# A change to a kernel

A Trainium2 kernel in raw Bass. Each change is traced through the code before it is run; then its result is given, and at the end why.

## The inputs

From the reference program:

~~~python
D_MODEL = 1024
BATCH = 1
SEQ = 512
DEPTH = 2
N_META = 16
N_A_LAYERS = DEPTH // 2
N_B_LAYERS = DEPTH - N_A_LAYERS
CONV_WIDTH = 31
HEAD_DIM = 64
N_HEADS = D_MODEL // HEAD_DIM
N_KV_HEADS = 4
Q_PER_KV = N_HEADS // N_KV_HEADS
WINDOW = 128
BLOCK = 128
D_FF = -(-8 * D_MODEL // (3 * 256)) * 256
NORM_EPS = 1e-6
NEG_INF = -1e30
kernel_name = "yoco_conformer_swa_sink_hybrid"
_drawn_inputs = setup_inputs
def setup_inputs(seed: int = 0) -> dict:
    key = jax.random.key(seed)
    ks = jax.random.split(key, 21)
    out_scale = (2 * DEPTH) ** -0.5
    kvd = 2 * N_KV_HEADS * HEAD_DIM
    qd = N_HEADS * HEAD_DIM
    def nrm(k, shape, scale):
        return jax.random.normal(k, shape, jnp.float32) * scale
    def gain(k, shape):
        return 1.0 + nrm(k, shape, 0.02)
    return {
        "x": nrm(ks[0], (BATCH, SEQ, D_MODEL), 1.0),
        "meta_tokens": nrm(ks[1], (N_META, D_MODEL), 1.0),
        "norm_mix": gain(ks[2], (DEPTH, D_MODEL)),
        "norm_ffn": gain(ks[3], (DEPTH, D_MODEL)),
        "conv_w_in": nrm(ks[4], (N_A_LAYERS, D_MODEL, 2 * D_MODEL), D_MODEL ** -0.5),
        "conv_b_in": nrm(ks[5], (N_A_LAYERS, 2 * D_MODEL), 0.02),
        "conv_dw": nrm(ks[6], (N_A_LAYERS, CONV_WIDTH, D_MODEL), CONV_WIDTH ** -0.5),
        "conv_ln_g": gain(ks[7], (N_A_LAYERS, D_MODEL)),
        "conv_ln_b": nrm(ks[8], (N_A_LAYERS, D_MODEL), 0.02),
        "conv_w_out": nrm(ks[9], (N_A_LAYERS, D_MODEL, D_MODEL), D_MODEL ** -0.5 * out_scale),
        "conv_b_out": nrm(ks[10], (N_A_LAYERS, D_MODEL), 0.02),
        "kv_norm": gain(ks[11], (D_MODEL,)),
        "w_kv": nrm(ks[12], (D_MODEL, kvd), D_MODEL ** -0.5),
        "k_norm": gain(ks[13], (HEAD_DIM,)),
        "w_q": nrm(ks[14], (N_B_LAYERS, D_MODEL, qd), D_MODEL ** -0.5),
        "q_norm": gain(ks[15], (N_B_LAYERS, HEAD_DIM)),
        "attn_sinks": nrm(ks[16], (N_B_LAYERS, N_HEADS), 0.5),
        "w_o": nrm(ks[17], (N_B_LAYERS, qd, D_MODEL), qd ** -0.5 * out_scale),
        "ffn_w_gate": nrm(ks[18], (DEPTH, D_MODEL, D_FF), D_MODEL ** -0.5),
        "ffn_w_up": nrm(ks[19], (DEPTH, D_MODEL, D_FF), D_MODEL ** -0.5),
        "ffn_w_down": nrm(ks[20], (DEPTH, D_FF, D_MODEL), D_FF ** -0.5 * out_scale),
    }
def setup_inputs(seed=0):
    import zlib
    import numpy as np
    out = dict(_drawn_inputs(seed))
    spreads = {}
    factors = {'norm_mix': 7.891,
     'norm_ffn': 5.262,
     'conv_b_in': 7.614,
     'conv_ln_g': 7.497,
     'conv_ln_b': 8.0,
     'kv_norm': 8.0,
     'k_norm': 8.0,
     'q_norm': 8.0,
     'attn_sinks': 8.0}
    for name, (base, spread) in spreads.items():
        noise = np.random.default_rng([zlib.crc32(name.encode()), seed]).standard_normal(out[name].shape)
        drawn = base * np.exp(spread * noise) if base else spread * noise
        out[name] = __import__('jax').numpy.asarray(drawn.astype(out[name].dtype))
    for name, factor in factors.items():
        out[name] = (out[name] * factor).astype(out[name].dtype)
    return out
~~~

## The kernel

This version passes the check below. Parts that the changes do not touch are left out, as marked.

~~~python
from contextlib import ExitStack
import concourse.bass as bass
from concourse import mybir
F32 = mybir.dt.float32
F32R = mybir.dt.float32r
ACT = mybir.ActivationFunctionType
ALU = mybir.AluOpType
AX_X = mybir.AxisListType.X
P = 128
EPS = 1e-6
# ... lines 11 to 17 stand in the diff
                 conv_w_out, conv_b_out, kv_norm, w_kv, k_norm, w_q, q_norm, attn_sinks, w_o,
                 ffn_w_gate, ffn_w_up, ffn_w_down, out):
    _, SEQ, D = x.shape
    META = meta_tokens.shape[0]
    T = META + SEQ
    KT = D // P
    HALF = T // 2
# ... lines 25 to 31 stand in the diff
    PER = HEADS // GROUPS
    PAIRS = GROUPS // 2
    KV = GROUPS * DH
    FT = ffn_w_gate.shape[2] // P
    FH = [12, FT - 12]
    PARTS = [6, 5]
    assert (D, T, DH, TILES, GROUPS, PER, FT) == (1024, 528, 64, 4, 4, 4, 22)
    q = 0
    Q_IN = q; q += 2 * KT // SLOTS
# ... lines 41 to 59 left out
            O_O = o; o += KT
        for s in range(2):
            O_GU[L][s] = o; o += 2 * FH[s]
            O_DN[L][s] = o; o += KT
    G0 = [[0, FH[0]], [FT, FT + FH[0]]]
    R_MIX0, R_MEAN, R_VAR, R_FFN0, R_MIX1, R_FFN1 = range(6)
# ... lines 66 to 72 stand in the diff
    at = 0
    for name, n in (("mix0", KT), ("mix1", KT), ("ffn0", KT), ("ffn1", KT), ("b_in", 2 * KT), ("ln_g", KT),
                    ("ln_b", KT), ("b_out", KT), ("kv", KT)):
        rows[name] = at
        at += n
    NROWS = at
    units = [(a, b, i) for a in range(PAIRS) for b in range(2) for i in range(TILES)]
# ... lines 80 to 86 left out
    WINDOW_AT = [0, 0, P, 2 * P + META]
# ... lines 88 to 91 left out
    with ctx:
        def sb(name, shape, dt, where=ctx):
            return where.enter_context(nc.sbuf_tensor(name, shape, dt))
        def sem(name):
            return ctx.enter_context(nc.semaphore(name))
        h = sb("h", [P, KT, T], F32)
        act_hi = sb("act_hi", [P, KT, T], F32R)
# ... lines 99 to 102 left out
        tmp = sb("tmp", [P, 4, T], F32)
        sq = sb("sq", [P, 2, T], F32)
        acc = sb("acc", [P, T], F32)
        rb = sb("rb", [P, T], F32)
        ident = sb("ident", [P, P], F32)
# ... lines 108 to 116 left out
        rms_tok = sb("rms_tok", [P, 1 + TILES], F32)
        rk = sb("rk", [P, 5, (1 + TILES) * GROUPS], F32)
        rq = sb("rq", [P, 5, 2 * PER * TILES], F32)
        rqs = sb("rqs", [P, PAIRS, PER, TILES, 2], F32)
        smx = sb("smx", [P, BUFS, 8, PER], F32)
        sden = sb("sden", [P, BUFS, PER], F32)
        with ExitStack() as region:
            conv = sb("conv", [P, KT, T], F32, region)
            dw = sb("dw", [P, KT, 32], F32, region)
            dw_hi = sb("dw_hi", [P, KT, 32], F32R, region)
            dw_lo = sb("dw_lo", [P, KT, 32], F32R, region)
            apad = sb("apad", [P, PAD + T], F32, region)
            with ExitStack() as early:
                x_tok = sb("x_tok", [P, TILES, D], F32, early)
                meta_tok = sb("meta_tok", [META, D], F32, early)
                par_rows = sb("par_rows", [NROWS, P], F32, early)
                dw_rows = sb("dw_rows", [TAPS, D], F32, early)
            with ExitStack() as early:
                a_hi = sb("a_hi", [P, 2, PAD + T], F32R, early)
# ... lines 136 to 141 stand in the diff
            ln_lo = sb("ln_lo", [P, KT, T], F32R, region)
        with ExitStack() as region:
            hid_hi = sb("hid_hi", [P, FH[0], T], F32R, region)
            hid_lo = sb("hid_lo", [P, FH[0], T], F32R, region)
        with ExitStack() as region:
            q1 = sb("q1", [P, PER, SEQ], F32, region)
            kt = sb("kt", [P, PAIRS, KEYS], F32, region)
            v_hi = sb("v_hi", [P, 1 + TILES, KV], F32R, region)
            v_lo = sb("v_lo", [P, 1 + TILES, KV], F32R, region)
            with ExitStack() as early:
                q0 = sb("q0", [P, PER, SEQ], F32, early)
            o1_lo = sb("o1_lo", [P, PER, SEQ], F32R, region)
            with ExitStack() as early:
                kx = sb("kx", [P, 1 + TILES, KV], F32, early)
                kva_hi = sb("kva_hi", [P, 3, KT, P], F32R, early)
                kva_lo = sb("kva_lo", [P, 3, KT, P], F32R, early)
                kva = sb("kva", [P, 3, KT, P], F32, early)
# ... lines 159 to 164 left out
        ps = ctx.enter_context(nc.psum_tensor("ps", [P, 8, 512], F32))
        par_in, sink_in, dwr_in = sem("par_in"), sem("sink_in"), sem("dwr_in")
        x_in = [sem(f"x_in{i}") for i in range(1 + TILES)]
        landed = [sem(f"landed{c}") for c in range(SLOTS)]
        landed2 = [sem(f"landed_second_half{c}") for c in range(SLOTS)]
        hi_done, lo_done, used = sem("w_hi_done"), sem("w_lo_done"), sem("w_used")
        consts, zeroed = sem("consts"), sem("acc_zeroed")
        turned, turned_out = sem("turned"), sem("turned_out")
        dw_split = sem("dw_split")
        sq_done, acc_added = sem("sq_done"), sem("acc_added")
        ahi_done, alo_done = sem("act_hi_done"), sem("act_lo_done")
        st_ready, st_step, st_root = sem("st_ready"), sem("st_step"), sem("st_root")
        var_summed, tok_ready, tok_done = sem("var_summed"), sem("rms_tok_ready"), sem("rms_tok_done")
# ... lines 178 to 184 stand in the diff
                                                     sem("hid_lo_done"))
        kva_done, kvahi_done, kvalo_done, kv_ready = sem("kva_done"), sem("kva_hi"), sem("kva_lo"), sem("kv_ready")
        vhi_done, kx_done, ksq_done, k_step, k_sqrt = (sem("v_hi_done"), sem("kx_done"), sem("ksq_done"),
                                                      sem("k_step"), sem("k_sqrt"))
        kt_ready, kt_done = sem("kt_ready"), sem("kt_done")
        q_out, qsq_done, qss_ready = sem("q_out"), sem("qsq_done"), sem("q_sums")
        rq_step, rq_sqrt = sem("rq_step"), sem("rq_sqrt")
        s_ready, s_read, m_step, p_exp, p_step, p_norm = (sem("s_ready"), sem("s_read"), sem("m_step"), sem("p_exp"),
                                                         sem("p_step"), sem("p_norm"))
        pt_ready, ptm_done, pthi_done, ptlo_done, pv_ready = (sem("pt_ready"), sem("pt_meta_done"), sem("pt_hi_done"),
                                                             sem("pt_lo_done"), sem("pv_ready"))
        ohi_done, olo_done = sem("o_hi_done"), sem("o_lo_done")
        outT_ready, out_sb, out_sent = sem("out_turned"), sem("out_copied"), [sem("out_sent0"), sem("out_sent1")]
        v_low, gqk_done = sem("v_low_done"), sem("gqk_done")
# ... lines 199 to 204 stand in the diff
        def slot_bank(o):
            return 2 * (o % 2)
        def pair_view(bank, cols=None):
            return ps[:, bank:bank + 2, 0:HALF]
        def two(ap):
            return ap.rearrange("p (b n) -> p b n", b=2)
        def quad_loop(eng, start, count, body):
            body(start, True)
            if count > 1:
                with eng.Fori(start + 1, start + count) as qd:
                    body(qd, False)
# ... lines 216 to 227 left out
        def _(sp):
# ... lines 229 to 233 left out
            def load(qd, c, src, k):
                if not (isinstance(qd, int) and qd == 0):
                    sp.wait_ge(lo_done, n_of(qd, c) - SLOTS + 1)
                sp.dma_start(raw[:, c, 0:k * P].rearrange("p (k n) -> p k n", k=k), src).then_inc(landed[c], 16)
            w_in = conv_w_in[0].rearrange("(k p) n -> p k n", p=P)
            def conv_in(qd, first):
                for c in range(SLOTS):
                    ct = (qd - Q_IN) * 2 + c // 2
                    col = col_of(ct + (KT if c % 2 == 0 else 0))
                    load(qd, c, w_in[:, :, bass.ds(col, P)], KT)
# ... lines 244 to 266 left out
            def load_q(a):
                for r in range(PER):
                    sp.wait_ge(lo_done, n_of((Q_Q0, Q_Q1)[a], r) - SLOTS + 1)
                    dst = raw[:, r, :].rearrange("p (k n) -> p k n", k=KT)
# ... lines 271 to 281 left out
            for m in range(KT):
                c = m % 4
                sp.wait_ge(lo_done, n_of(Q_O + m // 4, c) - SLOTS + 1)
                for b in range(2):
                    for a in range(PAIRS):
                        dst = raw[b * DH:(b + 1) * DH, c, a * PER * P:(a + 1) * PER * P]
# ... lines 288 to 292 left out
        def _(act):
# ... lines 294 to 303 left out
            def hi(qd, c):
# ... lines 305 to 315 left out
                act.activation(w_hi[:, c, :], raw[:, c, :], ACT.Copy).then_inc(hi_done, 1)
            def square(r, k, src, ready, count):
                act.wait_ge(ready, count)
                if k >= 2 and r == R_VAR:
                    act.wait_ge(var_summed, k - 1)
                elif k >= 2:
                    act.wait_ge(acc_added, ADDED[r] + k - 1)
                return act.activation(sq[:, k % 2, :], src, ACT.Square).then_inc(sq_done, 1)
            def prep(r, k, gain, ready, count):
                square(r, k, h[:, k, :], ready, count)
                act.activation(act_hi[:, k, :], h[:, k, :], ACT.Copy,
                               scale=par[:, rows[gain] + k:rows[gain] + k + 1]).then_inc(ahi_done, 1)
            def stat_root(r):
                act.wait_ge(st_step, steps_before(r) + 1)
                act.activation(tmp[:, 3, :], tmp[:, 2, :], ACT.Ln).then_inc(st_root, 1)
                act.wait_ge(st_root, 2 * roots_before(r) + 1)
                act.activation(rb[:, :], tmp[:, 3, :], ACT.Exp, scale=-0.5).then_inc(st_root, 1)
            for c in range(LAG_HI):
                hi(0, c)
            act.wait_ge(turned_out, 2)
            act.activation(dw_hi[:, :, 0:TAPS], dw[:, :, 0:TAPS], ACT.Copy).then_inc(dw_split, 1)
            act.wait_ge(turned_out, 2 + 1 + 2 * TILES)
            for k in range(KT):
# ... lines 339 to 350 stand in the diff
                    act.activation(tmp[:, 1, :], tmp[:, 0, :], ACT.Sigmoid,
# ... lines 352 to 361 stand in the diff
            for k in range(KT):
                act.wait_ge(ln_mul, k + 1)
                if k >= 2:
                    act.wait_ge(lnlo_done, k - 1)
                act.activation(tmp[:, k % 2, :], conv[:, k, :], ACT.Silu,
                               scale=par[:, rows["ln_g"] + k:rows["ln_g"] + k + 1],
                               bias=par[:, rows["ln_b"] + k:rows["ln_b"] + k + 1]).then_inc(ln_silu, 1)
                act.wait_ge(ln_silu, k + 1)
                act.activation(ln_hi[:, k, :], tmp[:, k % 2, :], ACT.Copy).then_inc(lnhi_done, 1)
            for m in range(KT):
                hi(Q_CO, m + LAG_HI)
                prep(R_FFN0, m, "ffn0", slot_free, O_CO + m + 1)
            stat_root(R_FFN0)
            def ffn(L, s, gain, round_):
                N = T if L == 0 else SEQ
                def hid_hi_of(qd, e):
# ... lines 378 to 380 left out
                    act.activation(hid_hi[:, bass.ds(fi, 1), 0:N], tmp[:, 3:4, 0:N], ACT.Copy)\
                       .then_inc(hidhi_done, 1)
                def gu(qd, first):
                    for e in range(2):
# ... lines 385 to 390 left out
                        act.activation(tmp[:, 1, 0:N], tmp[:, 0, 0:N], ACT.Silu).then_inc(silu_done, 1)
# ... lines 392 to 396 left out
                def dn(qd, first):
                    for e in range(2):
# ... lines 399 to 401 left out
                        if s == 1 and L == 0:
                            act.wait_ge(slot_free, O_DN[L][s] + m + 1)
                            if not (first):
                                act.wait_ge(acc_added, ADDED[round_] + m - 1)
                            act.activation(sq[:, e, :], h[:, bass.ds(m, 1), :].rearrange("p a t -> p (a t)"),
                                           ACT.Square).then_inc(sq_done, 1)
                            act.activation(act_hi[:, bass.ds(m, 1), :], h[:, bass.ds(m, 1), :], ACT.Copy,
                                           scale=par[:, bass.ds(rows[gain] + m, 1)]).then_inc(ahi_done, 1)
                        if s == 1 and L == 1 and not (first and e == 0):
                            send(qd, e - 1, first)
                def send(qd, e, first):
# ... lines 413 to 417 left out
                    act.activation(tmp[:, 2 + z, 0:SEQ], ps[:, 4 + z, :], ACT.Copy).then_inc(out_sb, 1)
# ... lines 419 to 433 left out
            def q_tile(j):
# ... lines 435 to 437 left out
                act.activation(sq[:, j % 2, 0:SEQ], q_of(j // PER)[:, j % PER, :], ACT.Square).then_inc(qsq_done, 1)
            def kv_high(t):
# ... lines 440 to 442 left out
                act.activation(kva_hi[:, t % 3], kva[:, t % 3], ACT.Copy).then_inc(kvahi_done, 1)
            def v_high(t):
# ... lines 445 to 450 left out
                act.activation(v_hi[:, t, :], ps[:, 4 + t % 3, KV:2 * KV], ACT.Copy,
                               scale=rms_tok[:, t:t + 1]).then_inc(vhi_done, 1)
# ... lines 453 to 473 left out
            act.wait_ge(kx_done, 1 + TILES)
            act.activation(tmp2k, kx[:, :, :].rearrange("p t n -> p (t n)"), ACT.Square).then_inc(ksq_done, 1)
# ... lines 476 to 480 left out
            def exps(u):
# ... lines 482 to 484 left out
                for r in range(PER):
                    act.activation(s_sb[:, w, r, 0:n], s_sb[:, w, r, 0:n], ACT.Exp, bias=smx[:, w, 3, r:r + 1],
                                   scale=rqs[:, a, r, i, b:b + 1], accum_out=smx[:, w, 6, r:r + 1]).then_inc(p_exp, 1)
                act.activation(smx[:, w, 5, :], smx[:, w, 4, :], ACT.Exp).then_inc(p_exp, 1)
            def pt_high(u):
# ... lines 490 to 493 left out
                act.activation(pt_hi[:, u % 2, 1, :], ps[:, 5, :], ACT.Copy).then_inc(pthi_done, 1)
                if i > 0:
                    act.activation(pt_hi[:, u % 2, 0, :], ps[:, 4, :], ACT.Copy).then_inc(pthi_done, 1)
                act.activation(sq[0:META, u % 2, 0:PER * P], ps[0:META, 6, :], ACT.Copy).then_inc(ptm_done, 1)
            def o_high(u):
# ... lines 499 to 501 left out
                act.activation((o0_hi, o1_hi)[a][rowsel, :, i * P:(i + 1) * P],
                               ps[rowsel, 7, :].rearrange("p (r n) -> p r n", r=PER), ACT.Copy).then_inc(ohi_done, 1)
# ... lines 504 to 527 left out
        def _(pool):
            pool.memset(ident[:, :], 0.0).then_inc(consts, 1)
# ... lines 530 to 533 left out
            pool.memset(apad[:, 0:PAD], 0.0).then_inc(consts, 1)
            pool.wait_ge(consts, 6)
            pool.affine_select(out=ident[:, :], in_=ident[:, :], compare_op=ALU.not_equal, fill=1.0, base=0,
# ... lines 537 to 542 left out
            for m_, at_ in ((mask_a, 0), (mask_b, META)):
                pool.affine_select(out=m_[:, at_:at_ + P], in_=m_[:, at_:at_ + P], compare_op=ALU.is_ge, fill=NEG,
                                   base=-1, pattern=[[1, P]], channel_multiplier=-1).then_inc(consts, 1)
            for m_, at_ in ((mask_a, P + META), (mask_b, META + P)):
                pool.affine_select(out=m_[:, at_:at_ + P], in_=m_[:, at_:at_ + P], compare_op=ALU.is_ge, fill=NEG,
                                   base=0, pattern=[[-1, P]], channel_multiplier=1).then_inc(consts, 1)
            def lo(qd, c):
                qd, c = (qd + c // SLOTS, c % SLOTS)
                if isinstance(qd, int) and qd >= QUADS:
                    return
                pool.wait_ge(hi_done, n_of(qd, c) + 1)
# ... lines 554 to 593 stand in the diff
                add_square(R_FFN0, m)
            zero(R_MIX1)
            def ffn(L, s, round_):
                N = T if L == 0 else SEQ
                def gu(qd, first):
                    for e in range(2):
                        fi = (qd - Q_GU[L][s]) * 2 + e
                        g = G0[L][s] + fi
                        lo(qd, 2 * e + LAG_LO)
                        lo(qd, 2 * e + 1 + LAG_LO)
                        pool.wait_ge(silu_done, g + 1)
                        pool.wait_ge(slot_free, O_GU[L][s] + 2 * fi + 2)
                        if not (isinstance(g, int) and g == 0):
                            pool.wait_ge(hidlo_done, g)
                        pool.tensor_tensor(tmp[:, 3, 0:N], tmp[:, 1, 0:N], tmp[:, 2, 0:N], ALU.mult)\
                            .then_inc(p_done, 1)
                quad_loop(pool, Q_GU[L][s], FH[s] // 2, gu)
                def dn(qd, first):
                    for e in range(2):
                        m = (qd - Q_DN[L][s]) * 2 + e
                        lo(qd, 2 * e + LAG_LO)
                        lo(qd, 2 * e + 1 + LAG_LO)
                        if L == 0 and s == 1:
                            add(round_, m, sq[:, e, :], sq_done, 8 * SQ0[round_] + m + 1)
# ... lines 618 to 643 left out
        def _(dve):
            dve.wait_ge(turned, 1)
            dve.tensor_copy(par[:, :], ps[:, 4, 0:NROWS]).then_inc(turned_out, 1)
            dve.wait_ge(turned, 2)
            dve.tensor_copy(dw[:, :, 0:TAPS], ps[:, 5, 0:KT * 32].rearrange("p (k w) -> p k w", w=32)[:, :, 0:TAPS])\
               .then_inc(turned_out, 1)
            dve.wait_ge(turned, 3)
            dve.tensor_copy(h[:, :, 0:META], ps[:, 0, 0:KT * META].rearrange("p (k n) -> p k n", k=KT))\
               .then_inc(turned_out, 1)
            for g in range(2 * TILES):
                i, kh = g // 2, g % 2
                dve.wait_ge(turned, 4 + g)
                dve.tensor_copy(h[:, 4 * kh:4 * kh + 4, META + i * P:META + (i + 1) * P],
                                ps[:, (g + 1) % 4, :].rearrange("p (k n) -> p k n", k=4)).then_inc(turned_out, 1)
            dve.wait_ge(dw_split, 1)
            dve.tensor_tensor(dw_lo[:, :, 0:TAPS], dw[:, :, 0:TAPS], dw_hi[:, :, 0:TAPS].bitcast(F32), ALU.subtract)\
               .then_inc(dw_split, 1)
# ... lines 661 to 666 left out
            def newton(s, step, base, sqrt_sem, sqrt_count, ms, sd, r, t, res, last=None):
# ... lines 668 to 670 left out
                dve.tensor_tensor(t, r, r, ALU.mult).then_inc(step, 1)
                dve.wait_ge(step, base + 2)
                dve.tensor_tensor(t, t, ms, ALU.mult).then_inc(step, 1)
                dve.wait_ge(step, base + 3)
                dve.tensor_scalar(t, t, -0.5, 1.5, ALU.mult, ALU.add).then_inc(step, 1)
                dve.wait_ge(step, base + 4)
                dve.tensor_tensor(res, r, t, ALU.mult).then_inc(step, 1)
            def stats(r):
                b0 = steps_before(r)
                ms, sd = tmp[:, 2, :], tmp[:, 3, :]
                dve.wait_ge(st_ready, r + 1)
                dve.tensor_scalar(two(ms), pair_view(SUM_BANK[r]), 1.0 / D, EPS, ALU.mult, ALU.add)\
                   .then_inc(st_step, 1)
                dve.wait_ge(st_root, 2 * roots_before(r) + 2)
                dve.tensor_tensor(sd, ms, rb[:, :], ALU.mult).then_inc(st_step, 1)
                dve.wait_ge(st_step, b0 + 2)
                dve.scalar_tensor_tensor(out=sd, in0=sd, scalar=-0.5, in1=rb[:, :], op0=ALU.mult, op1=ALU.mult)\
                   .then_inc(st_step, 1)
                dve.wait_ge(st_step, b0 + 3)
                dve.scalar_tensor_tensor(out=rb[:, :], in0=sd, scalar=1.5, in1=rb[:, :], op0=ALU.add, op1=ALU.mult)\
                   .then_inc(st_step, 1)
# ... lines 692 to 698 stand in the diff
                for e in range(2):
                    ct = (qd - Q_IN) * 2 + e
                    prime = first and e == 0
                    dve.wait_ge(used, 2 * ct + 1)
                    if not prime:
                        dve.wait_ge(sig_done, ct)
                    dve.tensor_tensor(two(tmp[:, 0, :]), pair_view(6 if first and e == 1 else 0), rb2, ALU.mult)\
                       .then_inc(slot_free, 1)
                    dve.wait_ge(used, 2 * ct + 2)
                    if not prime:
                        dve.wait_ge(a_done, ct)
                    dve.tensor_tensor(two(tmp[:, 2, :]), pair_view(2), rb2, ALU.mult).then_inc(slot_free, 1)
# ... lines 711 to 717 stand in the diff
                    dve.wait_ge(a_done, ct + 1)
                    def tap(w):
# ... lines 720 to 725 stand in the diff
                            dve.scalar_tensor_tensor(out=dst[:, :], in0=apad[:, w:w + T], scalar=tapw,
                                                     in1=dst[:, :], op0=ALU.mult, op1=ALU.add).then_inc(tap_done, 1)
                    for w in range(4):
                        tap(w)
                    dve.wait_ge(cahi_done, ct + 1)
                    dve.tensor_tensor(a_lo[:, e, :], apad[:, :], a_hi[:, e, :].bitcast(F32), ALU.subtract)\
                       .then_inc(calo_done, 1)
                    for w in range(4, DVE_TAPS):
                        tap(w)
                    dve.wait_ge(taps_pe, ct + 1)
# ... lines 736 to 743 stand in the diff
            for k in range(KT):
                dve.scalar_tensor_tensor(out=two(conv[:, k, :]), in0=pair_view(6), scalar=-1.0 / D,
                                         in1=two(conv[:, k, :]), op0=ALU.mult, op1=ALU.add).then_inc(cc_done, 1)
            dve.wait_ge(cc_done, KT)
            stats(R_VAR)
            def ln_low(k):
                dve.wait_ge(lnhi_done, k + 1)
                dve.tensor_tensor(ln_lo[:, k, :], tmp[:, k % 2, :], ln_hi[:, k, :].bitcast(F32), ALU.subtract)\
                   .then_inc(lnlo_done, 1)
            for k in range(KT):
                dve.tensor_tensor(conv[:, k, :], conv[:, k, :], rb[:, :], ALU.mult).then_inc(ln_mul, 1)
# ... lines 755 to 759 left out
            for m in range(KT):
                dve.wait_ge(used, n_of(Q_CO, m) + 1)
                dve.scalar_tensor_tensor(out=two(h[:, m, :]), in0=pair_view(slot_bank(O_CO + m)),
                                         scalar=par[:, rows["b_out"] + m:rows["b_out"] + m + 1], in1=two(h[:, m, :]),
                                         op0=ALU.add, op1=ALU.add).then_inc(slot_free, 1)
                if m >= 1:
                    prep(R_FFN0, m - 1, "ffn0")
            prep(R_FFN0, KT - 1, "ffn0")
            stats(R_FFN0)
            def ffn(L, s, gain, round_):
                N = T if L == 0 else SEQ
# ... lines 771 to 785 left out
                def gu(qd, first):
                    for e in range(2):
# ... lines 788 to 792 left out
                        dve.tensor_tensor(view(tmp[:, 0, 0:N]), bank(4 if first and s == 0 and e == 1 else 0), rbv,
                                          ALU.mult).then_inc(slot_free, 1)
# ... lines 795 to 799 left out
                        dve.tensor_tensor(view(tmp[:, 2, 0:N]), bank(2), rbv, ALU.mult).then_inc(slot_free, 1)
# ... lines 801 to 809 left out
                def dn(qd, first):
                    for e in range(2):
                        m = (qd - Q_DN[L][s]) * 2 + e
                        dve.wait_ge(used, n_of(qd, 2 * e + 1) + 1)
                        src = h[:, bass.ds(m, 1), T - N:T].rearrange("p a t -> p (a t)")
                        if L == 1 and s == 1:
                            if not first:
                                dve.wait_ge(outT_ready, m - 1)
                            dst = tmp[:, e, 0:N]
                        else:
                            dst = src
                        dve.tensor_tensor(view(dst), bank(2 * e), view(src), ALU.add).then_inc(slot_free, 1)
# ... lines 822 to 830 left out
            def kv_in(t):
# ... lines 832 to 835 left out
                dve.tensor_tensor(kva[:, t % 3], h[:, :, tok(t)], g, ALU.mult).then_inc(kva_done, 1)
# ... lines 837 to 840 left out
            def kv_out(t):
                src = ps[:, 4 + t % 3, :]
# ... lines 843 to 846 left out
                if t == 0:
                    dve.tensor_scalar(v_meta[0:META, :], src[0:META, KV:2 * KV], rms_tok[0:META, 0:1], None,
                                      ALU.mult).then_inc(v_low, 1)
# ... lines 850 to 855 left out
            def q_norms(a):
                n = 2 * TILES * PER
                dve.wait_ge(qss_ready, PER * (a + 1))
                dve.tensor_scalar(rq[:, 0, :], ps[:, 7, 0:n], 1.0 / DH, EPS, ALU.mult, ALU.add).then_inc(rq_step, 1)
# ... lines 860 to 862 left out
                dve.tensor_scalar(rqs[:, a].rearrange("p r i b -> p (r i b)"), rq[:, 4, :], DH ** -0.5, None,
                                  ALU.mult).then_inc(rq_step, 1)
# ... lines 865 to 872 left out
            dve.tensor_copy(rms_tok[:, :], ps[:, 7, P:P + 1 + TILES]).then_inc(tok_done, 1)
# ... lines 874 to 877 left out
            dve.tensor_tensor(gqk[:, :], gk[:, :], gq[:, :], ALU.mult).then_inc(gqk_done, 1)
# ... lines 879 to 887 left out
            dve.tensor_scalar(rk[:, 0, :], rk[:, 3, :], 1.0 / DH, EPS, ALU.mult, ALU.add).then_inc(k_step, 1)
# ... lines 889 to 903 left out
            for a in range(PAIRS):
# ... lines 905 to 907 left out
                for at_ in META_AT:
                    dve.tensor_copy(kt[:, a, at_:at_ + META], ps[:, 6, a * P:a * P + META]).then_inc(kt_done, 1)
# ... lines 910 to 922 left out
            def maxima(u):
# ... lines 924 to 927 left out
                dve.tensor_tensor(smx[:, w, 1, :], smx[:, w, 0, :], rqs[:, a, :, i, b], ALU.mult).then_inc(m_step, 1)
# ... lines 929 to 931 left out
                dve.tensor_scalar(smx[:, w, 3, :], smx[:, w, 2, :], -1.0, None, ALU.mult).then_inc(m_step, 1)
                dve.wait_ge(m_step, 4 * u + 3)
                dve.tensor_tensor(smx[:, w, 4, :], smx[:, w, 3, :], sink, ALU.add).then_inc(m_step, 1)
            def denominators(u):
# ... lines 936 to 939 left out
                dve.tensor_tensor(sden[:, w, :], smx[:, w, 6, :], smx[:, w, 5, :], ALU.add).then_inc(p_step, 1)
# ... lines 941 to 987 left out
        def _(pe):
            pe.wait_ge(consts, CONSTS)
            pe.wait_ge(par_in, 16 * 9)
            pe.transpose(ps[:, 4, 0:NROWS], par_rows[:, :], ident[0:NROWS, 0:NROWS]).then_inc(turned, 1)
# ... lines 992 to 1001 left out
            for g in range(2 * TILES):
                i, kh = g // 2, g % 2
                pe.wait_ge(x_in[1 + i], 16)
                if g >= 3:
                    pe.wait_ge(turned_out, 2 + g - 2)
# ... lines 1007 to 1010 left out
            pe.wait_ge(turned_out, 2 + 1 + 2 * TILES)
# ... lines 1012 to 1025 left out
            def product(qd, c, o_, bank, ins, nk, k0, wide, first, last, ready=None, base=0, colf=None):
                pe.wait_ge(lo_done, n_of(qd, c) + 1)
                if first and not (isinstance(o_, int) and o_ < 2):
                    pe.wait_ge(slot_free, o_ - 1)
                colf = colf or cols
                for k in range(nk):
                    if ready is not None:
                        pe.wait_ge(ready, base + k0 + k + 1)
                    mm = three(outs(bank, wide), chunk(c, k), colf(ins[0], k0 + k, wide), colf(ins[1], k0 + k, wide),
                               first and k == 0, last and k == nk - 1)
# ... lines 1036 to 1044 left out
                        mm = three(outs(2 * e, wide), chunk(c + e, k), cols(ins[0], k, wide), cols(ins[1], k, wide),
                                   k == 0, k == KT - 1)
                        if k == KT - 1:
                            mm.then_inc(used, 1)
            def spread_sum(r, src, start, stop):
                for z in range(2):
                    mm = pe.matmul(ps[:, SUM_BANK[r] + z, 0:HALF], ones[:, :], src[:, z * HALF:(z + 1) * HALF],
# ... lines 1052 to 1058 stand in the diff
            act_in = (act_hi, act_lo)
# ... lines 1060 to 1071 stand in the diff
                mm.then_inc(taps_pe, 1)
            def conv_in(qd, first):
                if first:
                    two_primed(qd, 0, O_IN, act_in, True, alo_done, 0)
                    stats(R_MIX0)
                    pe.wait_ge(st_step, 1)
                    product(qd, 2, O_IN, 6, act_in, KT, 0, True, True, True)
                    taps(qd, 0)
                    product(qd, 3, O_IN + 3, 2, act_in, KT, 0, True, True, True)
                else:
                    for e in range(2):
                        ct = (qd - Q_IN) * 2 + e
                        product(qd, 2 * e, O_IN + 2 * ct, 0, act_in, KT, 0, True, True, True)
                        taps(qd, e - 1)
                        product(qd, 2 * e + 1, O_IN + 2 * ct + 1, 2, act_in, KT, 0, True, True, True)
            quad_loop(pe, Q_IN, 4, conv_in)
            taps(Q_IN + 3, 1)
# ... lines 1089 to 1096 stand in the diff
            two_primed(Q_CO, 0, O_CO, (ln_hi, ln_lo), True, lnlo_done, 0)
            for m in range(2, KT):
                product(Q_CO + m // 4, m % 4, O_CO + m, slot_bank(O_CO + m), (ln_hi, ln_lo), KT, 0, True, True, True)
            def ffn(L, s, round_):
                wide = L == 0
                def gu(qd, first):
                    if first and s == 0:
# ... lines 1104 to 1112 left out
                quad_loop(pe, Q_GU[L][s], FH[s] // 2, gu)
                hid_cols = lambda t, k, w_: [t[:, k, 0:HALF], t[:, k, HALF:T]] if w_ else [t[:, k, 0:SEQ]]
                def turn(qd, e):
# ... lines 1116 to 1118 left out
                    if not (isinstance(m, int) and m < 2):
                        pe.wait_ge(out_sb, m - 1)
                    for i in range(TILES):
# ... lines 1122 to 1148 left out
            def q_sums(j):
                if j == 0:
                    pe.wait_ge(st_step, steps_before(R_MIX1) + 1)
# ... lines 1152 to 1154 left out
                for i in range(TILES):
                    at_ = ((j % PER) * TILES + i) * 2
# ... lines 1157 to 1185 left out
            for k in range(KT):
                pe.wait_ge(alo_done, 8 * PREP[R_MIX1] + k + 1)
# ... lines 1188 to 1198 left out
            pe.wait_ge(st_step, steps_before(R_MIX1) + STEPS[R_MIX1])
            for t in range(1 + TILES):
                at_ = 0 if t == 0 else META + (t - 1) * P
# ... lines 1202 to 1224 left out
            pe.wait_ge(kt_done, PAIRS * (TILES + 2))
            def scores(u):
# ... lines 1227 to 1230 left out
                n, at_ = keys_of(i), WINDOW_AT[i]
                for r in range(PER):
# ... lines 1233 to 1235 left out
                    pe.matmul(ps[:, S_BANKS[s_ % 3], 0:n], q_of(a)[half, r, i * P:(i + 1) * P],
                              kt[half, a, at_:at_ + n], start=True, stop=True).then_inc(s_ready, 1)
# ... lines 1238 to 1274 left out
            def o_cols(t, k, wide):
                src = (o0_hi, o1_hi) if t is o0_hi else (o0_lo, o1_lo)
# ... lines 1277 to 1300 left out
~~~

## The check

Each version is built for the chip and then run in the instruction-level simulator with its race detector on. The run must end, and the outputs must be finite and agree with the reference within bounds. A version can fail by a data race, a semaphore race, a deadlock, NaN or inf, wrong values, a read of memory that it has not written, or a refusal by the build. The simulator fills memory that was never written with NaN and refuses most reads of bytes that still belong to an earlier tile.

## Change 1, to the kernel above

~~~diff
--- before.py
+++ after.py
@@ -11,7 +11,8 @@
 NEG = -1e30
 SLOTS = 4
 WIDE = 1024
-PE_TAPS = 10
+PE_TAPS = 7
+AP_TAPS = 6
 LAG_HI = 3
 LAG_LO = 2
 def trunk_kernel(nc, x, meta_tokens, norm_mix, norm_ffn, conv_w_in, conv_b_in, conv_dw, conv_ln_g, conv_ln_b,
@@ -25,7 +26,8 @@
     TILES = SEQ // P
     TAPS = conv_dw.shape[1]
     PAD = TAPS - 1
-    DVE_TAPS = TAPS - PE_TAPS
+    DVE_TAPS = TAPS - PE_TAPS - AP_TAPS
+    AP0, PE0 = DVE_TAPS, DVE_TAPS + AP_TAPS
     DH = k_norm.shape[0]
     HEADS = attn_sinks.shape[1]
     GROUPS = w_kv.shape[1] // (2 * DH)
@@ -66,7 +68,7 @@
     STEPS = [4, 0, 4, 4, 4, 4]
     PREP = {R_MIX0: 0, R_FFN0: 1, R_MIX1: 2, R_FFN1: 3}
     SQ0 = {R_MIX0: 0, R_VAR: 1, R_FFN0: 2, R_MIX1: 3, R_FFN1: 4}
-    ADDED = {R_MIX0: 0, R_MEAN: 8, R_FFN0: 15, R_MIX1: 23, R_FFN1: 31}
+    ADDED = {R_MIX0: 0, R_MEAN: 7, R_FFN0: 14, R_MIX1: 22, R_FFN1: 30}
     SUM_BANK = [6, 6, 4, 6, 6, 6]
     ACCS = [R_MIX0, R_MEAN, R_FFN0, R_MIX1, R_FFN1]
     rows = {}
@@ -136,6 +138,8 @@
                 a_lo = sb("a_lo", [P, 2, PAD + T], F32R, early)
                 ca = sb("ca", [P, T], F32, early)
                 cb = sb("cb", [P, T], F32, early)
+                cp = sb("cp", [P, 2, T], F32, early)
+                prod = sb("prod", [P, 2, T], F32, early)
                 dg_hi = sb("dg_hi", [P, 2, PE_TAPS, P], F32R, early)
                 dg_lo = sb("dg_lo", [P, 2, PE_TAPS, P], F32R, early)
             ln_hi = sb("ln_hi", [P, KT, T], F32R, region)
@@ -178,7 +182,9 @@
         slot_free = sem("slot_free")
         sig_done, a_done, cahi_done, calo_done = sem("sig_done"), sem("a_done"), sem("conv_a_hi"), sem("conv_a_lo")
         tap_done, taps_pe, conv_mix, c_done = sem("tap_done"), sem("taps_pe"), sem("conv_mix"), sem("c_done")
-        dg_done = sem("dg_done")
+        c_sum = sem("conv_summed")
+        dg_done, prod_done, prod_added, t_done = (sem("dg_done"), sem("tap_products"), sem("tap_products_added"),
+                                                  sem("vector_and_tensor_taps"))
         cc_done, ln_mul, ln_silu, lnhi_done, lnlo_done = (sem("cc_done"), sem("ln_mul"), sem("ln_silu"),
                                                          sem("ln_hi_done"), sem("ln_lo_done"))
         silu_done, p_done, hidhi_done, hidlo_done = (sem("silu_done"), sem("hid_product"), sem("hid_hi_done"),
@@ -199,6 +205,7 @@
         n_k = (1 + TILES) * KV
         tmp2k = tmp[:, :, :].rearrange("p a t -> p (a t)")[:, 0:n_k]
         v_meta = tmp[:, :, :].rearrange("p a t -> p (a t)")[:, n_k:n_k + KV]
+        sq_first = [sq[:, 0, :], sq[:, 1, :]] + [tmp[:, b, :] for b in range(4)] + [ca[:, :], cb[:, :]]
         block = ctx.enter_context(nc.Block())
         def n_of(qd, c):
             return qd * SLOTS + c
@@ -339,12 +346,21 @@
                 act.activation(act_hi[:, k, :], h[:, k, :], ACT.Copy,
                                scale=par[:, rows["mix0"] + k:rows["mix0"] + k + 1]).then_inc(ahi_done, 1)
             for k in range(KT):
-                square(R_MIX0, k, h[:, k, :], turned_out, 2 + 1 + 2 * TILES)
+                act.activation(sq_first[k], h[:, k, :], ACT.Square).then_inc(sq_done, 1)
             stat_root(R_MIX0)
             def conv_in(qd, first):
                 for e in range(2):
                     ct = (qd - Q_IN) * 2 + e
                     hi(qd, 2 * e + LAG_HI)
+                    if first and e == 0:
+                        act.wait_ge(dw_split, 2)
+                    if not first:
+                        act.wait_ge(taps_pe, ct - 1)
+                    for dst, src in ((dg_hi, dw_hi), (dg_lo, dw_lo)):
+                        for w in range(PE_TAPS):
+                            tapw = src[:, bass.ds(ct, 1), PE0 + w:PE0 + w + 1].bitcast(F32)
+                            act.activation(dst[:, e, w, :], ident[:, :], ACT.Copy,
+                                           scale=tapw.rearrange("p a w -> p (a w)")).then_inc(dg_done, 1)
                     act.wait_ge(slot_free, O_IN + 2 * ct + 1)
                     if not (first and e == 0):
                         act.wait_ge(a_done, ct)
@@ -352,10 +368,23 @@
                                    bias=par[:, bass.ds(rows["b_in"] + KT + ct, 1)]).then_inc(sig_done, 1)
                     hi(qd, 2 * e + 1 + LAG_HI)
                     act.wait_ge(a_done, ct + 1)
-                    if not first:
-                        act.wait_ge(taps_pe, ct - 1)
                     act.activation(a_hi[:, e, :], apad[:, :], ACT.Copy).then_inc(cahi_done, 1)
+                    for w in range(AP_TAPS):
+                        if not (first and e == 0 and w < 2):
+                            n = (AP_TAPS - 1) * ct
+                            act.wait_ge(prod_added, n if w < 2 else n + w - 2 + (w == 2))
+                        tapw = dw[:, bass.ds(ct, 1), AP0 + w:AP0 + w + 1].rearrange("p a w -> p (a w)")
+                        act.activation(prod[:, w % 2, :], apad[:, AP0 + w:AP0 + w + T], ACT.Copy, scale=tapw)\
+                           .then_inc(prod_done, 1)
+                    if not (first and e == 0):
+                        keep(qd, e - 1)
+            def keep(qd, e):
+                ct = (qd - Q_IN) * 2 + e
+                act.wait_ge(c_sum, ct + 1)
+                act.activation(conv[:, bass.ds(ct, 1), :].rearrange("p a t -> p (a t)"), cp[:, e % 2, :], ACT.Copy)\
+                   .then_inc(c_done, 1)
             quad_loop(act, Q_IN, 4, conv_in)
+            keep(Q_IN + 3, 1)
             for k in range(KT):
                 square(R_VAR, k, conv[:, k, :], cc_done, k + 1)
             stat_root(R_VAR)
@@ -554,40 +583,47 @@
                 pool.tensor_tensor(w_lo[:, c, :], raw[:, c, :], w_hi[:, c, :].bitcast(F32), ALU.subtract)\
                     .then_inc(lo_done, 1)
             def zero(r):
-                if r > 0:
-                    pool.wait_ge(st_ready, ACCS[ACCS.index(r) - 1] + 1)
+                pool.wait_ge(st_ready, ACCS[ACCS.index(r) - 1] + 1)
                 pool.memset(acc[:, :], 0.0).then_inc(zeroed, 1)
             def add(r, k, src, ready, count):
                 pool.wait_ge(ready, count)
                 if isinstance(k, int) and k == 0:
-                    pool.wait_ge(zeroed, ACCS.index(r) + 1)
+                    pool.wait_ge(zeroed, ACCS.index(r))
                 else:
                     pool.wait_ge(acc_added, ADDED[r] + k)
                 pool.tensor_tensor(acc[:, :], acc[:, :], src, ALU.add).then_inc(acc_added, 1)
             def add_square(r, k):
                 add(r, k, sq[:, k % 2, :], sq_done, 8 * SQ0[r] + k + 1)
-            zero(R_MIX0)
             for c in range(LAG_LO):
                 lo(0, c)
-            for k in range(KT):
-                add_square(R_MIX0, k)
-            zero(R_MEAN)
             def conv_in(qd, first):
                 for e in range(2):
                     ct = (qd - Q_IN) * 2 + e
+                    lo(qd, 2 * e + LAG_LO)
+                    lo(qd, 2 * e + 1 + LAG_LO)
+                    for w in range(1, AP_TAPS):
+                        pool.wait_ge(prod_done, AP_TAPS * ct + w + 1)
+                        if w == 1:
+                            if not first:
+                                pool.wait_ge(c_done, ct - 1)
+                                pool.wait_ge(acc_added, ADDED[R_MEAN] + ct - 1)
+                            pool.tensor_tensor(cp[:, e, :], prod[:, 0, :], prod[:, 1, :], ALU.add)\
+                                .then_inc(prod_added, 1)
+                        else:
+                            pool.wait_ge(prod_added, (AP_TAPS - 1) * ct + w - 1)
+                            pool.tensor_tensor(cp[:, e, :], cp[:, e, :], prod[:, w % 2, :], ALU.add)\
+                                .then_inc(prod_added, 1)
+                    pool.wait_ge(prod_added, (AP_TAPS - 1) * (ct + 1))
+                    pool.wait_ge(t_done, ct + 1)
+                    pool.tensor_tensor(cp[:, e, :], ca[:, :], cp[:, e, :], ALU.add).then_inc(c_sum, 1)
                     if first and e == 0:
-                        pool.wait_ge(dw_split, 2)
-                    if not first:
-                        pool.wait_ge(taps_pe, ct - 1)
-                    for dst, src in ((dg_hi, dw_hi), (dg_lo, dw_lo)):
-                        w = src[:, bass.ds(ct, 1), DVE_TAPS:TAPS].bitcast(F32).rearrange("p a w -> p (a w)")
-                        pool.tensor_tensor(dst[:, e], ident[:, :].unsqueeze(1).broadcast_to([P, PE_TAPS, P]),
-                                           w.unsqueeze(2).broadcast_to([P, PE_TAPS, P]), ALU.mult)\
-                            .then_inc(dg_done, 1)
-                        lo(qd, 2 * e + (dst is dg_lo) + LAG_LO)
-                    if not (first and e == 0):
-                        add(R_MEAN, ct - 1, conv[:, bass.ds(ct - 1, 1), :].rearrange("p a t -> p (a t)"), c_done, ct)
-            quad_loop(pool, Q_IN, 4, conv_in)
+                        zero(R_MEAN)
+                    if not (isinstance(ct, int) and ct == KT - 1):
+                        add(R_MEAN, ct, cp[:, e, :], c_sum, ct + 1)
+            conv_in(Q_IN, True)
+            with pool.Fori(Q_IN + 1, Q_IN + 3) as qd:
+                conv_in(qd, False)
+            conv_in(Q_IN + 3, False)
             zero(R_FFN0)
             for m in range(KT):
                 lo(Q_CO, m + LAG_LO)
@@ -692,7 +728,14 @@
                 dve.wait_ge(st_step, b0 + 4)
             for k in range(KT):
                 prep(R_MIX0, k, "mix0")
+            for k in range(1, KT):
+                dve.wait_ge(sq_done, k + 1)
+                if k >= 2:
+                    dve.wait_ge(acc_added, k - 1)
+                dve.tensor_tensor(acc[:, :], sq_first[0] if k == 1 else acc[:, :], sq_first[k], ALU.add)\
+                   .then_inc(acc_added, 1)
             dve.wait_ge(consts, CONSTS)
+            dve.wait_ge(acc_added, KT - 1)
             stats(R_MIX0)
             rb2 = two(rb[:, :])
             def conv_in(qd, first):
@@ -711,7 +754,8 @@
                     dve.wait_ge(sig_done, ct + 1)
                     dve.wait_ge(slot_free, O_IN + 2 * ct + 2)
                     if not prime:
-                        dve.wait_ge(c_done, ct)
+                        dve.wait_ge(t_done, ct)
+                        dve.wait_ge(prod_done, AP_TAPS * ct)
                     dve.scalar_tensor_tensor(out=apad[:, PAD:PAD + T], in0=tmp[:, 2, :],
                                              scalar=par[:, bass.ds(rows["b_in"] + ct, 1)], in1=tmp[:, 1, :],
                                              op0=ALU.add, op1=ALU.mult).then_inc(a_done, 1)
@@ -720,6 +764,8 @@
                         dst = (ca, cb)[w % 2]
                         tapw = dw[:, bass.ds(ct, 1), w:w + 1].rearrange("p a w -> p (a w)")
                         if w < 2:
+                            if w == 0 and not prime:
+                                dve.wait_ge(c_sum, ct)
                             dve.tensor_scalar(dst[:, :], apad[:, w:w + T], tapw, None, ALU.mult).then_inc(tap_done, 1)
                         else:
                             dve.wait_ge(tap_done, DVE_TAPS * ct + w - 1)
@@ -736,8 +782,7 @@
                     dve.wait_ge(tap_done, DVE_TAPS * (ct + 1))
                     dve.tensor_tensor(two(cb[:, :]), pair_view(4), two(cb[:, :]), ALU.add).then_inc(conv_mix, 1)
                     dve.wait_ge(conv_mix, ct + 1)
-                    dve.tensor_tensor(conv[:, bass.ds(ct, 1), :].rearrange("p a t -> p (a t)"), ca[:, :], cb[:, :],
-                                      ALU.add).then_inc(c_done, 1)
+                    dve.tensor_tensor(ca[:, :], ca[:, :], cb[:, :], ALU.add).then_inc(t_done, 1)
             quad_loop(dve, Q_IN, 4, conv_in)
             dve.wait_ge(st_ready, R_MEAN + 1)
             dve.wait_ge(c_done, KT)
@@ -1052,7 +1097,7 @@
                                    start=start, stop=stop)
                 return mm
             def stats(r):
-                pe.wait_ge(acc_added, ADDED[r] + 8)
+                pe.wait_ge(acc_added, ADDED[r] + (KT - 1 if r == R_MIX0 else KT))
                 if r > 0:
                     pe.wait_ge(st_step, steps_before(r))
                 spread_sum(r, acc, True, True).then_inc(st_ready, 1)
@@ -1060,12 +1105,12 @@
             def taps(qd, e):
                 ct = (qd - Q_IN) * 2 + e
                 pe.wait_ge(calo_done, ct + 1)
-                pe.wait_ge(dg_done, 2 * ct + 2)
+                pe.wait_ge(dg_done, 2 * PE_TAPS * (ct + 1))
                 if not (isinstance(ct, int) and ct == 0):
                     pe.wait_ge(conv_mix, ct)
                 e = e % 2
                 for w in range(PE_TAPS):
-                    at_ = DVE_TAPS + w
+                    at_ = PE0 + w
                     rng = lambda t: [t[:, e, at_ + HALF * z:at_ + HALF * (z + 1)] for z in range(2)]
                     mm = three(outs(4, True), (dg_hi[:, e, w, :], dg_lo[:, e, w, :]), rng(a_hi), rng(a_lo),
                                w == 0, w == PE_TAPS - 1)
@@ -1089,8 +1134,8 @@
             pe.wait_ge(acc_added, ADDED[R_MEAN] + 7)
             pe.wait_ge(st_step, steps_before(R_MEAN))
             spread_sum(R_MEAN, acc, True, False)
-            pe.wait_ge(c_done, KT)
-            spread_sum(R_MEAN, conv[:, KT - 1, :], False, True).then_inc(st_ready, 1)
+            pe.wait_ge(c_sum, KT)
+            spread_sum(R_MEAN, cp[:, (KT - 1) % 2, :], False, True).then_inc(st_ready, 1)
             for k in range(KT):
                 pe.wait_ge(sq_done, 8 * SQ0[R_VAR] + k + 1)
                 spread_sum(R_VAR, sq[:, k % 2, :], k == 0, k == KT - 1).then_inc((var_summed, st_ready)[k == KT - 1], 1)
~~~

### Trace

1. Hunks in order.
   - Constants: `PE_TAPS` 10→7, `AP_TAPS = 6`, so `DVE_TAPS` = 31-7-6 = 18, `AP0` = 18, `PE0` = 24.
   - `ADDED`: later bases drop by one.
   - Buffers: `cp` and `prod`, each [P,2,T]; `dg_*` shrink.
   - Semaphores: `c_sum`, `prod_done`, `prod_added`, `t_done`.
   - `sq_first`: eight views over `sq`, `tmp`, `ca`, `cb`.
   - ScalarE: first squares, diagonals, products of taps 18..23, `keep` into `conv`.
   - GpSimd: round 0 sum and diagonals removed; `cp` sums added; loop peeled at both ends.
   - VectorE: round 0 sum, new waits, last add into `ca`.
   - TensorE: counts in `stats` and `taps`, tap offset, last mean term from `cp`.

2. Space. The early set is 2·4464 (`a_*`) + 2·2112 (`ca`, `cb`) + 2·4224 (`cp`, `prod`) + 2·7168 (`dg_*`) = 35936 bytes. With `conv` 16896, three `dw` tensors 3072 and `apad` 2232, the peak is 58136. The attention region holds at least `q1` 8192, `v_*` 10240, `o1_lo` 8192, `kx` 5120 and `kva*` 36864, which is 68608. The conv region does not set the maximum.

3. Round 0 squares. Do `ca` and `cb` overlie `x_tok` while it is still read? ScalarE has passed `act.wait_ge(turned_out, 2 + 1 + 2 * TILES)` = 11, and each such copy follows its transpose, so all token reads are over. The same wait covers `h` now that `square`'s wait is gone. Does the VectorE `prep` use `tmp` meanwhile? Its body is left out, so that stays unseen.

4. Round 0 sum. k=1 waits `sq_done` ≥ 2 and writes `acc` from two views, so no memset is needed. k=2 waits `acc_added` ≥ 1, and k=7 waits 6. The total is 7, and `stats` on TensorE waits 0+7. VectorE waits for 7 before `stats`, so `tmp[:, 2]` is overwritten only after its square was read. ScalarE's write of `tmp[:, 3]` follows `st_step`. The first tap writes to `ca` and `cb` come later on VectorE, after that same completion wait.

5. Two engines raise `acc_added`. Can GpSimd's eighth arrive before VectorE's seventh? `zero(R_MEAN)` waits `st_ready` ≥ 1, raised after TensorE waited for 7, and `add` at k=0 waits `zeroed` ≥ 1. Order is fixed. Later `zeroed` indices: FFN0 2, MIX1 3, FFN1 4, matching one fewer zeroing. Mean adds run for ct 0..6, giving 14 = `ADDED[R_FFN0]`; then 22 and 30.

6. Diagonals on ScalarE. `ident` comes from GpSimd; TensorE waited on `CONSTS` before the transposes behind `turned_out`, so ScalarE is behind it. `dw_lo` is behind `dw_split` ≥ 2. Slot reuse: ct=2 waits `taps_pe` ≥ 1, the end of taps 0; ct=7 waits 6, taps 5. Increments are 14 per ct, and `taps` waits 14(ct+1): 14, 28, ..., 112. Index `PE0 + w` reaches 30, inside 31. The scale is a [P,1] fp32 view, as the Trainium skill's ScalarE page allows; the input is SBUF fp32. The earlier `taps_pe` wait still precedes the `a_hi` write.

7. Products. `prod[:, w % 2]` is overwritten by w=2 after n+1 adds (add w=1 read both slots), by w=3 after n+1, by w=4 after n+2, by w=5 after n+3. Add w=2 releases slot 0 at n+2 and add w=3 releases slot 1 at n+3: exact. The next ct waits n=5ct for w<2, so ct=1 waits 5. GpSimd waits `prod_done` ≥ 6ct+w+1, the product it reads. Columns run 18..23 plus 528, at most 551 of 558. The zero pad was written before `CONSTS`.

8. `apad` reuse. VectorE at ct waits `t_done` ≥ ct (its taps finished through `tap_done`) and `prod_done` ≥ 6ct. ScalarE's `a_hi` read is covered by `cahi_done`. The `a_lo` read precedes `taps_pe`, hence `t_done`. Closed.

9. `cp` reuse. For ct=2, GpSimd waits `c_done` ≥ 1 and `acc_added` ≥ 7+1: both readers of ct 0 are done. For ct=7 it waits 6 and 13: adds 0..5 and keeps 0..5. Within a ct each add waits for the previous one, and the final sum waits 5(ct+1). `keep(qd, e - 1)` at e=0 uses slot -1 % 2 = 1, the odd predecessor. Seven keeps in the loop plus one afterwards give `c_done` = 8.

10. `ca` and `cb`. The last VectorE add writes `ca` in place, and GpSimd reads it behind `t_done` ≥ ct+1. The next write of `ca` waits `c_sum` ≥ ct; the next write of `cb` is behind `t_done` ≥ ct.

11. Can these waits form a cycle? Take ct=3. GpSimd first makes low chunks 8 and 9, needing high 9 from ScalarE's trip 3 start, which lies behind `keep` of ct 1 and `c_sum` ≥ 2, from GpSimd's trip 1. ScalarE products wait for `a_done` ≥ 4, which needs chunk 7, made at GpSimd trip 2. GpSimd's `t_done` ≥ 4 needs taps 3, which TensorE issues after chunk 8; that low chunk was made at the start of the same GpSimd trip. ScalarE `keep` of ct 2 needs `c_sum` ≥ 3, from trip 2, whose taps follow chunk 6. VectorE's wait on `c_sum` ≥ 3 needs the products and taps of ct 2. No edge returns.

12. First and last trips. At ct=0, TensorE issues chunk 2 before `taps(qd, 0)`, and chunk 2 is made before GpSimd's first product wait. `zero(R_MEAN)` waits on `stats`, which precedes chunk 2 on TensorE. At ct=7, `taps(Q_IN + 3, 1)` follows the loop; low chunks 16 and 17 are made first, and the following loop resumes at 18. GpSimd quads are 0, then 1 and 2 by `Fori(Q_IN + 1, Q_IN + 3)`, then 3: all eight ct.

13. `ln_hi` and `ln_lo` overlie `cp`, `prod` and `dg_*`. Is a late `cp` read exposed? TensorE reads `cp[:, 1]` after `c_sum` ≥ 8 and then raises `st_ready` to 2. VectorE waits for that and for `c_done` ≥ 8 before centring, and `ln_hi` follows `ln_mul`. GpSimd's last `cp` reads are behind `acc_added` ≥ 14 and `c_sum` ≥ 8. Closed.

14. Values. Taps 0..17, 18..23 and 24..30 cover all 31 once. The mean sums seven `cp` results plus the eighth by matmul, and `keep` copies those same results to `conv`. ScalarE products are fp32 by its page, so precision does not fall. New operands on GpSimd are all SBUF.

15. No fault is found. The riskiest new access is the reuse of `cp` under two readers, closed by `pool.wait_ge(c_done, ct - 1)` with `pool.wait_ge(acc_added, ADDED[R_MEAN] + ct - 1)`. The residual risk is in left-out lines, such as the VectorE `prep` body. The forecast is that the version passes.

Verdict before the run: it passes the check (chance of passing: 88 in 100).

### Result

The version passed the check.

## Why change 1 passed

A near version read memory that it had not written, or went out of bounds:

~~~text
RuntimeError: Attempt to read data for sbuf tensor conv (id: 32) accessed memory that's uninitialized
~~~

From that version to this one (the hunks that bear on the fault; 3 others are left out):

~~~diff
--- before.py
+++ after.py
@@ -376,5 +377,13 @@
                         act.activation(prod[:, w % 2, :], apad[:, AP0 + w:AP0 + w + T], ACT.Copy, scale=tapw)\
                            .then_inc(prod_done, 1)
+                    if not (first and e == 0):
+                        keep(qd, e - 1)
+            def keep(qd, e):
+                ct = (qd - Q_IN) * 2 + e
+                act.wait_ge(c_sum, ct + 1)
+                act.activation(conv[:, bass.ds(ct, 1), :].rearrange("p a t -> p (a t)"), cp[:, e % 2, :], ACT.Copy)\
+                   .then_inc(c_done, 1)
             quad_loop(act, Q_IN, 4, conv_in)
+            keep(Q_IN + 3, 1)
             for k in range(KT):
                 square(R_VAR, k, conv[:, k, :], cc_done, k + 1)
@@ -596,20 +605,20 @@
                         pool.wait_ge(prod_done, AP_TAPS * ct + w + 1)
                         if w == 1:
-                            if not (first and e == 0):
-                                pool.wait_ge(c_done, ct)
-                            pool.tensor_tensor(cp[:, :], prod[:, 0, :], prod[:, 1, :], ALU.add)\
+                            if not first:
+                                pool.wait_ge(c_done, ct - 1)
+                                pool.wait_ge(acc_added, ADDED[R_MEAN] + ct - 1)
+                            pool.tensor_tensor(cp[:, e, :], prod[:, 0, :], prod[:, 1, :], ALU.add)\
                                 .then_inc(prod_added, 1)
                         else:
                             pool.wait_ge(prod_added, (AP_TAPS - 1) * ct + w - 1)
-                            pool.tensor_tensor(cp[:, :], cp[:, :], prod[:, w % 2, :], ALU.add)\
+                            pool.tensor_tensor(cp[:, e, :], cp[:, e, :], prod[:, w % 2, :], ALU.add)\
                                 .then_inc(prod_added, 1)
                     pool.wait_ge(prod_added, (AP_TAPS - 1) * (ct + 1))
                     pool.wait_ge(t_done, ct + 1)
-                    tile = conv[:, bass.ds(ct, 1), :].rearrange("p a t -> p (a t)")
-                    pool.tensor_tensor(cp[:, :], ca[:, :], cp[:, :], ALU.add).then_inc(c_done, 1)
+                    pool.tensor_tensor(cp[:, e, :], ca[:, :], cp[:, e, :], ALU.add).then_inc(c_sum, 1)
                     if first and e == 0:
                         zero(R_MEAN)
                     if not (isinstance(ct, int) and ct == KT - 1):
-                        add(R_MEAN, ct, tile, c_done, ct + 1)
+                        add(R_MEAN, ct, cp[:, e, :], c_sum, ct + 1)
             conv_in(Q_IN, True)
             with pool.Fori(Q_IN + 1, Q_IN + 3) as qd:
@@ -1126,6 +1135,6 @@
             pe.wait_ge(st_step, steps_before(R_MEAN))
             spread_sum(R_MEAN, acc, True, False)
-            pe.wait_ge(c_done, KT)
-            spread_sum(R_MEAN, conv[:, KT - 1, :], False, True).then_inc(st_ready, 1)
+            pe.wait_ge(c_sum, KT)
+            spread_sum(R_MEAN, cp[:, (KT - 1) % 2, :], False, True).then_inc(st_ready, 1)
             for k in range(KT):
                 pe.wait_ge(sq_done, 8 * SQ0[R_VAR] + k + 1)
~~~

The easiest place to break was `conv`. The change turns the only write of it in this phase, VectorE's last add, into `dve.tensor_tensor(ca[:, :], ca[:, :], cb[:, :], ALU.add).then_inc(t_done, 1)`, while centring and the variance squares still read `conv`. The line that keeps it right is ScalarE's `keep`, which copies `cp[:, e % 2, :]` into `conv` behind `act.wait_ge(c_sum, ct + 1)` and raises `c_done`. Seven keeps run in the loop and one after it, so `dve.wait_ge(c_done, KT)` means all eight columns are written.

In the near version GpSimd's last add wrote `cp` and raised `c_done`, but no printed line wrote `conv` in this phase. Its mean add read `tile`, a view of `conv`, and TensorE read `conv[:, KT - 1, :]`. The message names uninitialized `conv`; the first reader was likely the mean add at ct 0. The semaphore claimed a write that never happened. The rule comes from the check and the message: a version can fail by a read of memory that it has not written.

Here both mean readers take `cp` behind `c_sum`. The two `cp` slots are protected by `pool.wait_ge(c_done, ct - 1)` and `pool.wait_ge(acc_added, ADDED[R_MEAN] + ct - 1)`: at ct 2 these are 1 and 8, so the copy and the mean add of ct 0 are finished before the slot is rewritten.

On a chip. No chip run of this version is shown, and a pass in the simulator leaves that open.

The trace in hindsight. The forecast was right. Steps 9, 13 and 14 decided it: eight keeps fill `conv`, centring waits `c_done` ≥ 8, and the mean reads `cp`. The recount agrees: 35936 and 58136 bytes, 14 diagonals per ct, `prod` releases at n+1 to n+3, `acc_added` ending at 14, low chunks 16 and 17 before 18. Step 15 ranked reuse of `cp` above the missing writer of `conv`, which is where the near version failed. Step 3 left the body of VectorE's `prep` open because it is not printed; the passing run settles that for the simulator only.

To carry over. When a change redirects the last write of a buffer into a scratch tile and moves its semaphore, list every remaining reader of the old buffer and find the instruction that now writes it. Then check that the scratch slot's reuse waits for both the copy and every other reader.
